# A change to a kernel

A Trainium2 kernel in raw Bass. Each change is traced through the code before it is run; then its result is given, and at the end why.

## The inputs

From the reference program:

~~~python
D_MODEL = 1024
BATCH = 1
SEQ = 256
DEPTH = 2
CHUNK = 64
Q_BLOCK = 128
HEAD_DIM = 64
H_SPARSE = 8
H_FOX = 8
H_IDX = 8
D_IDX = 64
TOPK_MAX = 256
ROPE_THETA = 500000.0
ROT_DIM = HEAD_DIM // 4
ROT_DIM_IDX = D_IDX // 4
D_FF = 2816
CONV_W = 3
N_BRANCH = 2
EPS = 1e-6
NEG_INF = -1e30
W_SPARSE = H_SPARSE * HEAD_DIM
W_FOX = H_FOX * HEAD_DIM
IN_SPLITS = (W_SPARSE, HEAD_DIM, HEAD_DIM, H_IDX * D_IDX, D_IDX, H_IDX,
             W_FOX, W_FOX, W_FOX, H_FOX, N_BRANCH * D_MODEL)
N_IN = W_SPARSE + 2 * HEAD_DIM + H_IDX * D_IDX + D_IDX + H_IDX + 3 * W_FOX + H_FOX + N_BRANCH * D_MODEL
N_BRANCH_2 = 5
BRANCH_W = D_MODEL // 4
HG_HEADS = 4
HG_DK = BRANCH_W // HG_HEADS
HG_CHUNK = 64
CONF_K = 31
SC_K = 3
AT_HEADS = 4
AT_KV_HEADS = 2
AT_HD = BRANCH_W // AT_HEADS
AT_BLOCK = 128
AT_WINDOW = 128
REL_BUCKETS = 32
REL_MAX_DIST = 128
MEM_LEN = 256
MEM_HEADS = 4
MEM_HD = BRANCH_W // MEM_HEADS
IN_WIDTH = sum(IN_COLS)
F32 = jnp.float32
_drawn_inputs = setup_inputs
def setup_inputs(seed=0):
    out = dict(first_inputs(seed))
    for name, value in second_inputs(seed + 1).items():
        if name != "x":
            out[name + "_2"] = value
    return out
def setup_inputs(seed=0):
    import zlib
    import numpy as np
    out = dict(_drawn_inputs(seed))
    spreads = {}
    factors = {'conf_dw_b_2': 10.362,
     'conf_ln_b_2': 18.98,
     'attn_sink_2': 39.475,
     'mem_norm_2': 8.0,
     'hg_lb_logits_2': 7.636,
     'hg_onorm_2': 4.532,
     'conf_ln_g_2': 7.125,
     'rel_bias_2': 4.856}
    for name, (base, spread) in spreads.items():
        noise = np.random.default_rng([zlib.crc32(name.encode()), seed]).standard_normal(out[name].shape)
        drawn = base * np.exp(spread * noise) if base else spread * noise
        out[name] = jnp.asarray(drawn.astype(out[name].dtype))
    for name, factor in factors.items():
        out[name] = (out[name] * factor).astype(out[name].dtype)
    return out
~~~

## The kernel

This version passes the check below. Parts that the changes do not touch are left out, as marked.

~~~python
from contextlib import ExitStack
import numpy as np
import concourse.bass as bass
from concourse import mybir
F32 = mybir.dt.float32
F32R = mybir.dt.float32r
I32 = mybir.dt.int32
U8 = mybir.dt.uint8
ACT = mybir.ActivationFunctionType
ALU = mybir.AluOpType
AX_X = mybir.AxisListType.X
P = 128
S = 256
D = 1024
# ... lines 15 to 20 left out
DH = 64
N_Q, N_IDX, N_FOX = 8, 8, 8
FF = 2816
KF = FF // P
# ... lines 25 to 28 left out
OQF, OKF, OVF, OF, OG = 1224, 1736, 2248, 2760, 2768
BW = 256
OFF2 = dict(hq=0, hff=256, hfb=512, hi=768, hz=1024, ca=1280, cb=1536, cz=1792, sb=2048, sc=2304, sv=2560,
            sz=2816, aq=3072, ak=3328, av=3456, az=3584, mq=3840, mz=4096)
CONF_K, SC_K = 31, 3
BUCKETS, MAX_DIST, WINDOW = 32, 128, 128
GATED = 5
RING = 5
# ... lines 37 to 43 stand in the diff
    return h, h + 2
class Bank:
    def __init__(self, n):
        self.bank, self.free, self.taken, self.ready = n % BANKS, n // BANKS, n // BANKS + 1, None
class Step:
    def __init__(self, kind, subs, first, l=None, t=None, j=None, i=None, k=None, n=None, v=None, W=None,
                 H=None, q=None, a=None, hs=None, g=None, e=None, ps=None, psb=None, what=None, name=None,
                 src=None, after=None, prev=None, mode=None, hn=None, which=None, chunk=None, part=None,
                 eng=None, nv=None, np_=None, atts=None, pair=None, grp=None, turned=None, hp=None, slot=None,
                 values=None, norms=None, tp=None, pvs=None, base=None, br=None, other=None, scale=None,
                 lag=None, dir=None, prevn=None, k0=None, k1=None, ys=None, gate=None, sc_taken=None,
# ... lines 55 to 58 left out
        self.ps, self.psb, self.what, self.name, self.src, self.after, self.prev = ps, psb, what, name, src, after, prev
# ... lines 60 to 62 left out
        self.scale, self.lag, self.dir, self.prevn, self.k0, self.k1, self.ys = scale, lag, dir, prevn, k0, k1, ys
        self.gate, self.sc_taken, self.last_ready, self.group = gate, sc_taken, last_ready, group
class Plan:
    def __init__(self):
        self.steps, self.chunks, self.blocks = [], [], []
# ... lines 68 to 80 left out
    def filled(self, b):
        self.n_ready += 1
        b.ready = self.n_ready
    def full_bank(self):
        b = self.bank()
        self.filled(b)
        return b
    def matrix(self, tiles):
        subs = [s for t in tiles for s in t]
        subs += [None] * (-len(subs) % (2 * SUB))
        base = len(self.blocks)
        for i in range(0, len(subs), SUB):
            self.blocks.append(subs[i:i + SUB])
            self.block_last.append(None)
            if i % (2 * SUB) == 0:
                self.chunks.append(("w", base + i // SUB))
            self.block_chunk.append(len(self.chunks) - 1)
        out, n = [], 0
        for t in tiles:
            out.append([(base + (n + i) // SUB, (n + i) % SUB) for i in range(len(t))])
            n += len(t)
        return out
    def together(self, steps):
        for st in steps:
            st.group = steps
        return steps
    def add(self, kind, subs=(), **more):
        st = Step(kind, list(subs), self.first, **more)
        if st.subs:
            for b, _ in st.subs:
                self.block_last[b] = st.last_ready
            b, o = st.subs[-1]
            self.first = b + 1 if o == SUB - 1 else b
        self.steps.append(st)
        return st
def tile_cols(name, lead, pieces, rows=D, row0=0):
    return [(name, lead, row0 + k * P, pieces) for k in range(rows // P)]
def plan():
    p = Plan()
    def fm(kind, tile, **more):
        b = p.full_bank()
        return p.add(kind, subs=tile, ps=b, last_ready=b.ready, **more)
    def plain(name, lead, c0, n, rows=D):
        return p.matrix([tile_cols(name, lead, [(c0 + P * j, P)], rows) for j in range(n)])
    state = dict(parts=[], summed=None)
    def mod(l, g, part):
        p.chunks.append(("mod", (l, g, part)))
        st = p.add("mod", chunk=len(p.chunks) - 1, l=l, g=g, part=part, ps=p.full_bank())
        state["parts"].append(st.ps)
# ... lines 130 to 132 left out
    def reduce_mod():
        if state["summed"]:
            l, g = state["summed"]
            p.add("modred", ps=p.full_bank(), l=l, g=g, after=state["parts"])
            state.update(summed=None, parts=[])
    def some_mod(n=1):
        reduce_mod()
        for _ in range(min(n, len(queue))):
            l, g, part = queue.pop(0)
            mod(l, g, part)
    def att(name, l, t, H, W, slot, after, values):
# ... lines 144 to 146 left out
        for hp in range(H // 2):
            b = p.full_bank()
# ... lines 149 to 152 left out
    def att_out(c, mid=None):
        mid = list(mid or [])
        H = c["H"]
        norms = p.counts["norm"]
        tps = []
        def tp(hp):
            b = p.full_bank()
            n = p.count("tp")
            tps.append(p.add("tp", hp=hp, ps=b, n=n, **c))
            state[("L", c["slot"])] = b
        def pv(hp):
            p.add("pv", hp=hp, norms=norms, after=c["values"] if hp == 0 else [], n=p.count("pv"), tp=tps[hp], **c)
        tp(0)
        for hp in range(1, H // 2):
            tp(hp)
            if mid:
                mid.pop(0)()
            pv(hp - 1)
        if mid:
            mid.pop(0)()
        pv(H // 2 - 1)
        for f in mid:
            f()
        p.add("no", pvs=p.counts["pv"], **c)
# ... lines 177 to 180 left out
    def stats(after, src, tiles=None):
# ... lines 182 to 191 left out
    def norm(kind, after, src, i=None, rooted=False, **more):
# ... lines 193 to 207 left out
    for l in range(L1):
# ... lines 209 to 256 left out
        gates = []
# ... lines 258 to 277 left out
        att_out(s1, [gate, gate, gate])
        ots.append(att_turn(s0, 0))
        gate()
        ots.append(att_turn(s1, 0))
        gate()
        for q in range(4):
            ya = p.matrix([tile_cols("w_branch_a", l, [(P * (2 * q + i), P)], 512) for i in range(2)] +
                          [tile_cols("w_branch_b", l, [(P * (2 * q + i), P)], 512) for i in range(2)])
            for i in range(2):
                u = fm("y1", ya[i], j=2 * q + i, br=0, l=l, after=ots)
                fm("y1", ya[2 + i], j=2 * q + i, br=1, l=l, other=u.ps, n=p.count("y1"))
# ... lines 289 to 293 left out
        def out1(j):
            wos.append(fm("wo1", wo[j], j=j, l=l))
            return wos[j].ps
        made = stats([], "x", out1)
        p.together(wos[:3])
# ... lines 299 to 302 left out
        for j in range(KF):
            t = p.matrix([tile_cols("w_up", l, [(P * j, P)]), tile_cols("w_up", l, [(FF + P * j, P)])])
            a = p.full_bank()
            b = p.full_bank()
            last_up = p.add("up", prev=last_up if j else None, subs=t[0] + t[1], last_ready=b.ready, ps=a, psb=b,
                            j=j, l=l, n=p.count("up"))
            ups.append(last_up)
            if j == 1:
                p.together(ups[:2])
# ... lines 312 to 317 left out
        dn = p.matrix([tile_cols("w_down", l, [(P * j, P)], FF) for j in range(KD)])
        early = []
        if l == L1 - 1:
            mem_stats = stats(None, "mem")
            early = [fm("dn", dn[j], j=j, l=l).ps for j in range(3)]
            norm("mem", None, "mem", mem_stats, l=0)
        def down(j):
            if j < len(early):
                return early[j]
            ps = fm("dn", dn[j], j=j, l=l).ps
# ... lines 328 to 331 left out
    plan2(p, fm, plain, norm, stats, att, att_out, att_turn, x_stats)
    return p
def plan2(p, fm, plain, norm, stats, att, att_out, att_turn, x_stats):
    order = ("sc", "at", "mem", "cf", "hg")
    number = dict(hg=0, cf=1, sc=2, at=3, mem=4)
    def two(name, l, c0):
        return plain(name, l, c0, 2)
    def token_tiles(tiles, n, **more):
        us = []
        for t in range(NT):
            b = p.full_bank()
            p.add("tm", subs=[s for x in tiles for s in x] if t == NT - 1 else [], ps=b, last_ready=b.ready, t=t,
                  pair=tiles[0][0][0], n=n, q=0, **more)
            us.append(b)
        return us
    k0, v0 = two("w_mem_kv_2", 0, 0), two("w_mem_kv_2", 0, BW)
    kv_taken = [[st.ps for st in p.together([fm("p2", k0[j], what="mk", j=j, l=0, src="mem") for j in range(2)])]]
    norm("final", None, "x", x_stats, l=0)
    kv_taken[0] += token_tiles(v0, 2, what="mv", l=0, src="mem")
    first = stats([("xn", k + 1) for k in range(KD)], "x")
    p.add("load_bias", l=0, after=None)
    norm("mem2", None, "mem", -1, rooted=True, l=1)
    norm("gain", None, "x", first, l=0)
    k1, v1 = two("w_mem_kv_2", 1, 0), two("w_mem_kv_2", 1, BW)
    kv_taken.append([st.ps for st in p.together([fm("p2", k1[j], what="mk", j=j, l=1, src="mem") for j in range(2)])])
    kv_taken[1] += token_tiles(v1, 2, what="mv", l=1, src="mem")
    state = dict(z=None, lag=False, br=[None] * 4, brn=[0] * 4)
    hgo = [None]
    def z(name, l, proj, after, scale):
        for j in range(2):
            b = p.full_bank()
            n = p.count("z")
            st = p.add("z", subs=proj[j], ps=b, last_ready=b.ready, name=name, j=j, l=l, n=n, after=after[j],
                       slot=2 * order.index(name) + j, scale=scale, prev=state["z"], lag=state["lag"])
            state.update(z=st, lag=True)
    def zend(l):
        p.add("zend", l=l, prev=state["z"])
        state["lag"] = False
    points = []
    def point():
        if points:
            for f in points.pop(0):
                f()
    def gates(name, l):
        i = order.index(name)
        n = number[name]
        g = [tile_cols("w_gate_2", (l, n), [(P * j, P)]) for j in range(KD)]
        w = [tile_cols("w_branch_2", (l, n), [(P * j, P)], BW) for j in range(KD)]
        t = p.matrix(g[:4] + w[:4] + g[4:] + w[4:])
        gt = []
        for half in range(2):
# ... lines 383 to 389 stand in the diff
                           ys=p.counts["z"], n=p.count("br"), gate=gt[4 * half + j])
                state["br"][j], state["brn"][j] = b, p.counts["br"]
            point()
# ... lines 393 to 436 stand in the diff
        p.add("hgf", l=l, after=hf)
        hq = [fm("p2", u[4 + j], what="hq", j=j, l=l, src="h").ps for j in range(2)]
        p.add("hgscan", l=l)
        hv = token_tiles(u[6:8], 2, what="hv", l=l, src="h")
        sc_taken = []
        def hgs(v):
            def add():
                st = p.add("hgs", l=l, v=v, e=[p.full_bank() for _ in range(2)], after=[])
                sc_taken.extend(st.e)
            return add
        def hgd(v):
# ... lines 448 to 455 stand in the diff
            b = p.full_bank()
            hgo[0] = b
# ... lines 458 to 484 stand in the diff
            p.add("load_bias", l=l + 1, after=hgo[0])
        wo = plain("w_out_2", l, 0, KD)
        wos = []
        def out2(j):
            wos.append(fm("wo2", wo[j], j=j, l=l, i=p.counts["norm"] - 1))
            return wos[j].ps
        made = stats([], "z", out2)
        p.together(wos[:3])
        norm("z", None, "z", made, l=l)
        x_after = [("xz", l * KD + k + 1) for k in range(KD)]
def schedule():
# ... lines 496 to 501 left out
    for st in p.steps:
        st.upto = min(st.first + SPLIT, len(p.blocks)) - 1 if begun else 1 if st.kind == "norm" else -1
        while n <= st.upto:
            if p.block_chunk[n] not in order:
                order.append(p.block_chunk[n])
            n += 1
        if st.kind == "mod":
            order.append(st.chunk)
        begun = begun or st.kind == "norm"
    place = {c: i for i, c in enumerate(order)}
    p.chunks = [p.chunks[c] for c in order]
    p.block_chunk = [place[c] for c in p.block_chunk]
    for st in p.steps:
# ... lines 515 to 517 left out
def small_layout():
    at, n = {}, 0
    def put(name, width):
        nonlocal n
        at[name] = (n, n + width)
# ... lines 523 to 534 left out
    for l in range(L2):
# ... lines 536 to 540 left out
        put(("dww", l), 2 * CONF_K)
        put(("dwb", l), 2)
# ... lines 543 to 547 left out
    return at, n
SM, N_SM = small_layout()
def const_layout():
    at, n = {}, 0
    for name, width in (("ident", P), ("blocks", P), ("upto", P), ("one", 2 * P), ("zero", P), ("causal", P),
                        ("inv_freq", 8), ("sel_rhs", 2), ("sel_lhs", 16), ("eps", 1)):
        at[name] = (n, n + width)
        n += width
    return at, n
# ... lines 557 to 566 left out
def constants():
# ... lines 568 to 572 left out
    put("blocks", (i[:, None] // DH == i[None, :] // DH))
# ... lines 574 to 596 left out
def lay_out(a):
# ... lines 598 to 600 left out
    for c, (kind, what) in enumerate(p.chunks):
# ... lines 602 to 606 left out
        for h in range(2):
            for i, sub in enumerate(p.blocks[what + h]):
# ... lines 609 to 614 left out
                at = (h * SUB + i) * P
# ... lines 616 to 658 left out
    def inc(self, ins):
        self.n += 1
        return ins.then_inc(self.sem, 1)
# ... lines 662 to 667 left out
def program(nc, weights, small, const, levels, buckets, far, x_t, mem_t, pos, scratch, out):
    p = schedule()
    ctx = ExitStack()
    with ctx:
        def sb(name, shape, dt=F32):
# ... lines 673 to 675 left out
        ring = [sb(f"ring{i}", [P, 2 * SUB * P]) for i in range(RING)]
        WH = sb("w_hi", [P, SPLIT, SUB, P], F32R)
        WL = sb("w_lo", [P, SPLIT, SUB, P], F32R)
        x = sb("x", [P, KD, S])
        XH = sb("h_hi", [P, KD, S], F32R)
        XL = sb("h_lo", [P, KD, S], F32R)
        hb = sb("h_val", [P, KD, S])
        modacc = sb("modacc", [P, 4, 256])
        co = sb("co", [P, N_CO])
        sm = sb("sm", [P, N_SM])
        lev = sb("lev", [P, 7, P], U8)
        modv = sb("modv", [P, L1, 6, KD])
        cpad = sb("c_wide", [P, KD, 32])
        gp = sb("gain", [P, L1, 2, KD])
        mean2 = sb("mean2", [P, S])
        guess = sb("guess", [P, S])
        rsq = sb("rsq", [P, S])
        trig = sb("trig", [P, 2, NT, 8])
        stats8 = sb("stats8", [P, 6, 2, 8])
        lbv = sb("lbv", [P, 8, 4])
        nsink = sb("nsink", [P, L2, 4])
        base = -(-nc.sbuf_base // 32) * 32
        end = nc.sbuf_usable_end
        def place(name, shape, off, dt=F32):
            size = int(np.prod(shape[1:])) * (1 if dt == U8 else 4)
            assert base + off + size <= end, (name, base + off + size - end)
            return nc.alloc_sbuf_tensor_at(name, shape, dt, offset=base + off)
        R = place("rot", [P, NT, 20, DH], 0)
        lhs16 = place("lhs16", [16, 8, S], 0)
        OH = place("o_hi", [P, 8, S], 0, F32R)
        Va = place("v_a", [P, NT, DH], 10240)
# ... lines 707 to 738 left out
        av = place("act_val", [P, 3, S], 2 * KF * 1024 + 9216)
# ... lines 740 to 742 left out
        ctmp = place("ctmp", [P, 2, S], 24576)
# ... lines 744 to 750 left out
        PT2 = place("probs_t2", [P, 2, 512], 44032)
        rsqm = place("rsq_mem", [P, S], 57344)
        posb = place("pos_bias", [P, NT, 4, S], 48128)
        ypre = {"mem": place("y_mem", [P, 2, S], 56320), "at": place("y_at", [P, 2, S], 58368)}
        hq = place("hg_q", [P, 2, S], 34816)
        hk = place("hg_k", [P, 2, 2, S], 36864)
        hv = place("hg_v", [P, NT, BW], 40960)
        hc = place("hg_cum", [P, 2, 2, 258], 43008)
# ... lines 759 to 765 stand in the diff
        macc = place("macc", [P, KD, S], 64768)
        memt = place("mem_x", [P, KD, S], 64768)
        thz, yv = modacc[:, 0:2, :], modacc[:, 2:4, :]
        line = place("line", [P, 4, 512], 64768)
        bkt = place("bucket_of", [BUCKETS, 512], 48384)
        fart = place("far_of", [P, 512], 50432)
        levf = place("levels_f", [P, 7 * P], 54528)
# ... lines 773 to 776 left out
        bank = [ctx.enter_context(nc.psum_tensor(f"bank{b}", [P, 512], F32)) for b in range(BANKS)]
# ... lines 778 to 840 left out
        conf_conv = sem("conf_conv_done")
# ... lines 842 to 864 left out
        def ss(name, i=0, n=1):
            return sm[:, SM[name][0] + i:SM[name][0] + i + n]
        ident, ones, one2 = cc("ident"), co[:, CO["one"][0]:CO["one"][0] + P], cc("one")
        blocks64, upto1 = cc("blocks"), co[:, CO["upto"][0]:CO["upto"][0] + 2 * P]
        def lo_of(b):
            pool = (b + 1) // POOL_EVERY
# ... lines 871 to 931 left out
        def _(sp):
# ... lines 933 to 949 left out
        def _(pe):
# ... lines 951 to 1076 left out
            def lg(st):
                to = claim(st.ps)
                q, k, _ = heads_q(st)
# ... lines 1080 to 1098 left out
            def pv(st):
# ... lines 1100 to 1104 left out
                _, _, v = heads_q(st)
# ... lines 1106 to 1135 left out
            def p2(st):
# ... lines 1137 to 1144 left out
            def z(st):
                from_h(st)
# ... lines 1147 to 1153 left out
            def lnsum(st):
                to = claim(st.ps)
                pe.wait_ge(ln_sq if st.i else conf_conv, st.l + 1)
                src = ctmp if st.i else cc_
                pe.matmul(to[:, 0:S], ones, src[:, 0, :], start=True, stop=False)
                pe.matmul(to[:, 0:S], ones, src[:, 1, :], start=False, stop=True).then_inc(ready, 1)
            def hgs(st):
                if st.v < 0:
                    pe.wait_ge(k_ready, st.l + 1)
                    for u in st.after:
                        wait_taken(pe, u)
                else:
                    pe.wait_ge(qk_ready, 8 * st.l + 8 - st.v)
                q, k = factors(st)
                if st.v < 0:
                    q = hq
                for e, u in enumerate(st.e):
                    to = claim(u)
                    half = slice(DH * e, DH * e + DH)
                    for g in range(2):
                        for s in range(NT):
                            t = 1 - s if st.v == 7 else s
                            m = pe.matmul(to[:, (2 * g + s) * P:(2 * g + s + 1) * P], k[half, g, s * P:s * P + P],
                                          q[half, g, t * P:t * P + P], start=True, stop=True)
                    m.then_inc(ready, 1)
# ... lines 1179 to 1197 left out
            do = dict(setup=setup, root=root, norm=norm, mod=mod, modred=modred, tm=tm, tr=tr,
                      cum=cum, idx=idx, qkf=from_h, gate1=from_h, lg=lg, tp=tp, pv=pv, ot=ot, y1=y1, wo1=wo1, up=up,
                      dn=dn, p2=p2, sv=from_h, cb=from_h, hf=from_h, z=z, gate2=from_h, br=br, wo2=wo2, lnsum=lnsum,
                      hgs=hgs, hgo=hgo, hgn=hgn)
# ... lines 1202 to 1205 left out
        def _(act):
# ... lines 1207 to 1225 left out
            def stat(st):
# ... lines 1227 to 1234 left out
                if st.after is None:
                    act.wait_ge(x_in if st.src == "x" else mem_in, 16)
# ... lines 1237 to 1240 left out
                act.activation(hb[:, st.k, :], src_of(st.src)[:, st.k, :], ACT.Square).then_inc(sq_done, 1)
            def root(st):
                act.preload_act_table_set("natural_log_exp_and_others")
                act.wait_ge(sums_ready, st.i + 1)
                act.activation(guess[:], sums[:, 0:S], ACT.Ln, scale=1.0 / D, bias=cc("eps")).then_inc(ln_done, 1)
                act.wait_ge(ln_done, st.i + 1)
                act.activation(guess[:], guess[:], ACT.Exp, scale=-0.5).then_inc(guess_done, 1)
# ... lines 1248 to 1267 left out
            def tm(st):
# ... lines 1269 to 1271 left out
                if st.what in ("qi", "qa"):
                    h = 4 * st.q + (10 if st.what == "qa" else 0)
                    m = act.activation(R[:, t, h:h + 4, :], f[:, 0:256].rearrange("p (h d) -> p h d", d=DH), ACT.Copy,
                                       scale=0.125 if st.what == "qa" else 1.0)
# ... lines 1276 to 1278 left out
                elif st.what == "vf":
                    m = act.activation(Vf[:, t, st.q * 256:st.q * 256 + 256], f[:, 0:256], ACT.Copy)
                else:
                    kk = f[:, 0:2 * DH].rearrange("p (h d) -> p h d", d=DH)
                    act.activation(R[:, t, 8:19:10, :], kk, ACT.Copy)
                    act.activation(R[:, t, 9:20:10, :], kk, ACT.Copy)
                    act.activation(Va[:, t, :], f[:, 2 * DH:3 * DH], ACT.Copy)
                    m = act.activation(wf[:, t, :], f[:, 3 * DH:3 * DH + 16], ACT.Copy)
                m.then_inc(taken[st.ps.bank], 1)
            def decay(st):
                act.wait_ge(f_abs, st.l + 1)
                act.activation(fln[:], fab[:], ACT.Exp, scale=-1.0).then_inc(f_exp, 1)
                act.wait_ge(f_exp, st.l + 1)
                act.activation(fln[:], fln[:], ACT.Ln, bias=1.0).then_inc(f_log, 1)
            def idx(st):
# ... lines 1294 to 1296 left out
                act.activation(relu[:, st.n % 2, :].rearrange("p (e w) -> p e w", e=2)[:, :, 0:st.W],
                               bank[st.ps.bank][:].rearrange("p (e w) -> p e w", e=2)[:, :, 0:st.W], ACT.Relu,
                               scale=0.125).then_inc(taken[st.ps.bank], 1)
# ... lines 1300 to 1305 left out
            def qkf(st):
                wait_ready(act, st.ps)
                to = qf if st.what == "q" else kf
                act.activation(to[:, st.j, :], bank[st.ps.bank][:, 0:S], ACT.Copy,
                               scale=0.125 if st.what == "q" else 1.0).then_inc(taken[st.ps.bank], 1)
            def gate1(st):
# ... lines 1312 to 1314 left out
                act.activation(sig[:, st.j, :], bank[st.ps.bank][:, 0:S], ACT.Tanh,
                               scale=0.5).then_inc(taken[st.ps.bank], 1)
# ... lines 1317 to 1335 left out
            def ot(st):
                wait_ready(act, st.ps)
                n = st.H // 2
                if st.H == 4:
                    act.activation(ypre[{"mem": "mem", "win": "at"}[st.name]][:, :, st.t * P:st.t * P + P],
# ... lines 1341 to 1346 left out
            def y1(st):
                if st.br:
                    act.wait_ge(y_sum, st.n + 1)
                    act.activation(MH[:, st.j, :], ysum[:, 4 + st.j % 2, :], ACT.Copy, scale=0.5).then_inc(m_hi, 1)
            def up_tanh(prev):
                wait_taken(act, prev.ps)
                j = prev.j
                act.activation(th[:, j % 3, :], up_a[:, j % 3, :], ACT.Tanh, scale=0.5).then_inc(tanh_done, 1)
            def up_hi(l, j):
                n = l * KF + j
                act.wait_ge(glu, n + 1)
                act.activation(AH[:, j, :], av[:, j % 3, :], ACT.Copy).then_inc(a_hi, 1)
            def up(st):
                for u, to, c in ((st.ps, up_a, st.j), (st.psb, up_b, KF + st.j)):
                    wait_ready(act, u)
                    act.activation(to[:, st.j % 3, :], bank[u.bank][:, 0:S], ACT.Identity,
                                   scale=ss(("conv_w", st.l, 2), c), bias=ss(("conv_b", st.l), c)).then_inc(tap, 1)
# ... lines 1364 to 1374 left out
            def load_bias(st):
                if st.after is not None:
                    wait_ready(act, st.after)
                else:
                    act.wait_ge(x_norm, KD)
                for t in range(NT):
                    src = bass.AP(scratch, 2 * P - 1 - t * P, [[4 * 512 - 1, P], [512, 4], [1, S]])
                    act.dma_start(posb[:, t], src).then_inc(bias_in, 16)
            def p2(st):
# ... lines 1384 to 1395 stand in the diff
                act.activation(EX[:, st.dir, st.j, :], bank[st.ps.bank][:, 0:S], ACT.Exp,
                               scale=-1.0).then_inc(taken[st.ps.bank], 1)
            def z_hi(prev):
                act.wait_ge(y_val, prev.n + 1)
                act.activation(YH[:, prev.slot, :], yv[:, prev.n % 2, :], ACT.Copy).then_inc(y_hi, 1)
            def z(st):
                wait_ready(act, st.ps)
                act.activation(thz[:, st.n % 2, :], bank[st.ps.bank][:, 0:S], ACT.Tanh, scale=0.5).then_inc(z_tanh, 1)
                if st.lag:
                    z_hi(st.prev)
            def zend(st):
                z_hi(st.prev)
            def gate2(st):
# ... lines 1409 to 1411 left out
                act.activation(sig2[:, st.j % 4, :], bank[st.ps.bank][:, 0:S], ACT.Tanh,
                               scale=0.5).then_inc(taken[st.ps.bank], 1)
            def m2_high(l, j):
                act.wait_ge(macc_done, (l * GATED + GATED - 1) * KD + j + 1)
                act.activation(YH[:, j, :], macc[:, j, :], ACT.Copy, scale=0.5).then_inc(m2_hi, 1)
# ... lines 1417 to 1421 left out
            def wo2(st):
# ... lines 1423 to 1427 left out
                act.activation(macc[:, st.j, :], f, ACT.Copy, scale=ss(("npost", st.l), st.j)).then_inc(
                    taken[st.ps.bank], 1)
            def lnsum(st):
                wait_taken(act, st.ps)
                if st.i == 0:
                    act.activation(ctmp[:], cc_[:], ACT.Square).then_inc(ln_sq, 1)
                else:
                    act.activation(guess[:], mean2[:], ACT.Ln).then_inc(ln_log, 1)
                    act.wait_ge(ln_log, st.l + 1)
                    act.activation(guess[:], guess[:], ACT.Exp, scale=-0.5).then_inc(ln_guess, 1)
            def lnend(st):
                act.wait_ge(ln_n, st.l + 1)
                act.activation(ctmp[:], cc_[:], ACT.Tanh, scale=0.5).then_inc(ln_tanh, 1)
            def hgf(st):
# ... lines 1442 to 1444 left out
                for i in range(4):
                    v = EX[:, i // 2, i % 2, :]
                    m = act.activation(v, v, ACT.Ln, bias=1.0, scale=lbv[:, st.l, i:i + 1])
# ... lines 1448 to 1451 left out
            def hgd(st):
                act.wait_ge(e_diff, st.n + 1)
                e = EX[:].rearrange("p d g s -> p (d g s)").rearrange("p (b r h) -> p b r h", r=2, h=1 << st.v)
                act.activation(e[:, :, 0], e[:, :, 0], ACT.Exp, scale=-1.0)
# ... lines 1456 to 1459 left out
            def hgn(st):
# ... lines 1461 to 1463 left out
                act.activation(hb[:, 6:8, :], hb[:, 6:8, :], ACT.Exp, scale=-0.5).then_inc(hg_guess, 1)
            do = dict(setup=setup, mod=mod, stat=stat, root=root, norm=norm, tm=tm, decay=decay, idx=idx, tr=tr,
                      qkf=qkf, gate1=gate1,
                      ex=ex, tp=tp, ot=ot, y1=y1, up=up, upend=upend, load_bias=load_bias, p2=p2, cb=cb, hf=hf, z=z,
                      zend=zend, gate2=gate2, br=br, m2end=m2end, wo2=wo2, lnsum=lnsum, lnend=lnend, hgf=hgf, hgscan=hgscan,
                      hgd=hgd, hgo=hgo, hgn=hgn)
            for st in p.steps:
# ... lines 1471 to 1477 left out
        def _(ve):
# ... lines 1479 to 1483 left out
            ve.tensor_copy(cpad[:, :, 0], ss("c", 0, KD)).then_inc(c_ready, 1)
            def split_to(n):
                while split[0] <= n:
                    b = split[0]
                    if b % POOL_EVERY != POOL_EVERY - 1:
# ... lines 1489 to 1494 left out
            def step(ins):
                own.inc(ins)
                own.wait()
            def bounds():
                lb = [ss(("lb", l), 0, 4) for l in range(L2)]
                step(tt(lbv[:, 6, :], lb[0], lb[1], ALU.max))
# ... lines 1501 to 1567 left out
            def norm(st):
                if st.hn is not None:
                    v, hi, lo, rs, gain = output_of(st)
                    src = src_of(st.src)
# ... lines 1572 to 1648 left out
            def idx(st):
                wait_taken(ve, st.ps)
                for e, h in enumerate(pair_heads(st.hp)):
                    src = relu[:, st.n % 2, e * S:e * S + st.W]
                    w = wis[:, st.t, h:h + 1]
                    to = score[:, st.t, 0:st.W]
                    if st.hp == 0 and e == 0:
                        ve.tensor_scalar(to, src, w, None, ALU.mult).then_inc(scored, 1)
                    else:
                        ve.wait_ge(scored, 2 * st.n + e)
                        ve.scalar_tensor_tensor(to, src, w, to, ALU.mult, ALU.add).then_inc(scored, 1)
            def topk(st):
                W, t = st.W, st.t
                sc = score[:, t, 0:W]
# ... lines 1663 to 1718 left out
            def no(st):
                ve.wait_ge(exped, st.hs + st.H)
                if st.name == "win":
                    ve.wait_ge(sink_exp, 2 * st.l + st.t + 1)
                    step(tt(stats8[:, 2, st.a % 2, 0:4], stats8[:, 2, st.a % 2, 0:4], stats8[:, 4, st.a % 2, 0:4],
                            ALU.add))
                step(ve.reciprocal(stats8[:, 3, st.a % 2, 0:st.H], stats8[:, 2, st.a % 2, 0:st.H]))
                ve.wait_ge(pv_done, st.pvs)
                n = st.H * DH
                tt(out_of(st)[:, st.a % 2, 0:n].rearrange("p (h d) -> p h d", d=DH),
                   sums[:, 0:n].rearrange("p (h d) -> p h d", d=DH),
                   stats8[:, 3, st.a % 2, 0:st.H, None].broadcast_to([P, st.H, DH]),
                   ALU.mult).then_inc(o_norm, 1)
            def ot(st):
# ... lines 1733 to 1738 left out
                at = (slice(None), slice(st.base, st.base + n), slice(st.t * P, st.t * P + P))
                tt(OL[at], bank[st.ps.bank][:, 0:n * P].rearrange("p (j q) -> p j q", q=P), OH[at].bitcast(F32),
# ... lines 1741 to 1767 left out
            def up_glu(l, j):
                n = l * KF + j
                ve.wait_ge(tanh_done, n + 1)
                step(ve.scalar_tensor_tensor(th[:, j % 3, :], th[:, j % 3, :], 1.0, up_a[:, j % 3, :], ALU.add, ALU.mult))
                ve.scalar_tensor_tensor(av[:, j % 3, :], th[:, j % 3, :], 0.5, up_b[:, j % 3, :], ALU.mult,
                                        ALU.mult).then_inc(glu, 1)
            def up_lo(l, j):
                ve.wait_ge(a_hi, l * KF + j + 1)
                tt(AL[:, j, :], av[:, j % 3, :], AH[:, j, :].bitcast(F32), ALU.subtract).then_inc(a_lo, 1)
            def up(st):
                for i, (u, to, c) in enumerate(((st.ps, up_a, st.j), (st.psb, up_b, KF + st.j))):
# ... lines 1779 to 1781 left out
                    step(ve.scalar_tensor_tensor(v[:, 1:S], f[:, 0:S - 1], ss(("conv_w", st.l, 1), c), v[:, 1:S],
                                                 ALU.mult, ALU.add))
                    ve.scalar_tensor_tensor(v[:, 2:S], f[:, 0:S - 2], ss(("conv_w", st.l, 0), c), v[:, 2:S],
# ... lines 1785 to 1793 left out
            def sv(st):
# ... lines 1795 to 1800 left out
                tt(cvpad[:, st.j, 1:S + 1], ctmp[:, st.j, :], bank[st.ps.bank][:, 0:S], ALU.mult).then_inc(
                    taken[st.ps.bank], 1)
            def sconv(st):
# ... lines 1804 to 1806 left out
                for k in range(SC_K):
                    for g in range(2):
                        w = ss(("scw", st.l), 2 * k + g)
                        if k == 0:
                            own.inc(ve.tensor_scalar(ctmp[:, g, :], cvpad[:, g, 0:S], w, None, ALU.mult))
                        else:
                            own.inc(ve.scalar_tensor_tensor(ctmp[:, g, :], cvpad[:, g, k:k + S], w, ctmp[:, g, :],
                                                            ALU.mult, ALU.add))
                    own.wait()
                step(tt(sbv[:], sbv[:], ctmp[:], ALU.mult))
            def cb(st):
                wait_taken(ve, st.ps)
                wait_taken(ve, st.a)
# ... lines 1820 to 1826 stand in the diff
                    for g in range(2):
                        w = ss(("dww", st.l), 2 * k + g)
# ... lines 1829 to 1843 stand in the diff
                if st.i == 0:
                    own.wait()
                    ve.wait_ge(conf_conv, st.l + 1)
                    own.inc(ve.scalar_tensor_tensor(cc_[:, 0, :], f, -1.0 / BW, cc_[:, 0, :], ALU.mult, ALU.add))
                    ve.scalar_tensor_tensor(cc_[:, 1, :], f, -1.0 / BW, cc_[:, 1, :], ALU.mult,
                                            ALU.add).then_inc(taken[st.ps.bank], 1)
                    wait_taken(ve, st.ps)
# ... lines 1851 to 1854 left out
            def newton(t, m, g, r):
                step(tt(t, g, g, ALU.mult))
                step(ve.scalar_tensor_tensor(t, t, -0.5, m, ALU.mult, ALU.mult))
                step(ve.scalar_tensor_tensor(r, t, 1.5, g, ALU.add, ALU.mult))
            def lnend(st):
                ve.wait_ge(ln_guess, st.l + 1)
                newton(rsq[:], mean2[:], guess[:], rsq[:])
                for g in range(2):
                    own.inc(ve.scalar_tensor_tensor(cc_[:, g, :], cc_[:, g, :], ss(("lng", st.l), g), rsq[:], ALU.mult,
                                                    ALU.mult))
                own.wait()
                own.inc(ve.tensor_scalar(cc_[:, 0, :], cc_[:, 0, :], ss(("lnb", st.l), 0), None, ALU.add))
                ve.tensor_scalar(cc_[:, 1, :], cc_[:, 1, :], ss(("lnb", st.l), 1), None, ALU.add).then_inc(ln_n, 1)
                ve.wait_ge(ln_tanh, st.l + 1)
                own.wait()
                step(ve.scalar_tensor_tensor(cc_[:], ctmp[:], 1.0, cc_[:], ALU.add, ALU.mult))
            def hgf(st):
# ... lines 1872 to 1887 left out
            def hgd(st):
# ... lines 1889 to 1891 left out
                for d in range(2):
                    c = hc[:, 1 - d]
                    at = c[:, :, d:d + S].rearrange("p g (b w) -> p g b w", w=2 * h)
                    mid = c[:, :, 0:S].rearrange("p g (b w) -> p g b w", w=2 * h)[:, :, :, h:h + 1]
                    m = tt(EX[:, d].rearrange("p g (b w) -> p g b w", w=2 * h), at,
# ... lines 1897 to 1900 left out
            def hgm(st):
# ... lines 1902 to 1904 left out
                own.inc(tt(halves(q, 0, h, h), halves(EX[:], 0, 2 * S + h, h), halves(hq[:], 0, h, h), ALU.mult))
                tt(halves(k, 0, h, h), halves(EX[:], 2 * S, h, h), halves(hk[:], 0, 2 * S + h, h),
                   ALU.mult).then_inc(qk_ready, 1)
            def hgs(st):
                own.wait()
                for e, u in enumerate(st.e):
                    wait_ready(ve, u)
                    f = bank[u.bank][:].rearrange("p (a t) -> p a t", t=P)
                    if st.v < 0:
                        m = ve.tensor_copy(SC[:, e].rearrange("p g s t -> p (g s) t"), f)
                    elif st.v == 7:
                        m = ve.tensor_copy(SX[:, e].rearrange("p g s t -> p (g s) t"), f)
                    else:
                        m = ve.copy_predicated(SC[:, e].rearrange("p g s t -> p (g s) t"),
                                               lev[:, st.v:st.v + 1, :].broadcast_to([P, 4, P]), f)
                    m.then_inc(taken[u.bank], 1)
                    wait_taken(ve, u)
# ... lines 1922 to 1926 left out
            def hgn(st):
                wait_ready(ve, st.ps)
                ve.tensor_scalar(hb[:, 4:6, :].rearrange("p g s -> p (g s)"), bank[st.ps.bank][:], 1.0 / DH, EPS,
# ... lines 1930 to 1933 left out
                step(ve.scalar_tensor_tensor(hb[:, 0:2, :], hb[:, 0:2, :], ss(("onorm", st.l)), EX[:, 1], ALU.mult,
# ... lines 1935 to 1939 left out
            def z(st):
                if st.lag:
                    z_lo(st.prev)
                for u in st.after:
                    wait_taken(ve, u)
                src = {"mem": ypre["mem"], "at": ypre["at"], "sc": sbv, "cf": cc_, "hg": hb}[st.name][:, st.j, :]
                ve.wait_ge(z_tanh, st.n + 1)
                ve.scalar_tensor_tensor(thz[:, st.n % 2, :], thz[:, st.n % 2, :], 1.0, bank[st.ps.bank][:, 0:S], ALU.add,
                                        ALU.mult).then_inc(taken[st.ps.bank], 1)
                wait_taken(ve, st.ps)
                ve.scalar_tensor_tensor(yv[:, st.n % 2, :], thz[:, st.n % 2, :], st.scale, src, ALU.mult,
                                        ALU.mult).then_inc(y_val, 1)
            def zend(st):
                z_lo(st.prev)
# ... lines 1954 to 1968 left out
                    ve.scalar_tensor_tensor(g, g, 1.0, f, ALU.add, ALU.mult).then_inc(taken[st.ps.bank], 1)
                    if st.i == GATED - 1 and st.j:
                        m2_low(st.l, st.j - 1)
                    wait_taken(ve, st.ps)
                    tt(macc[:, st.j, :], macc[:, st.j, :], g, ALU.add).then_inc(macc_done, 1)
            def m2end(st):
                m2_low(st.l, KD - 1)
# ... lines 1976 to 1982 stand in the diff
                if late:
                    do[st.kind](st)
                split_to(st.upto)
                if st.kind in do and not late:
                    do[st.kind](st)
        @block.gpsimd
        def _(po):
            own = Chain(po, gps)
            split = [0]
            def split_to(n):
                while split[0] <= n:
                    b = split[0]
                    if b % POOL_EVERY == POOL_EVERY - 1:
# ... lines 1996 to 1999 left out
            def step(ins):
                own.inc(ins)
                own.wait()
            def norm(st):
# ... lines 2004 to 2007 left out
                src = src_of(st.src)
                for k in range(KV, KD):
                    step(po.tensor_tensor(v[:, k, :], src[:, k, :], rs[:], ALU.mult))
# ... lines 2011 to 2020 left out
            for st in p.steps:
# ... lines 2022 to 2027 left out
def kernel(**inputs):
# ... lines 2029 to 2034 left out
    scratch = nc.dram_tensor("scratch", (P, 4, 512), F32, kind="Internal")
# ... lines 2036 to 2039 left out
~~~

## The check

Each version is built for the chip and then run in the instruction-level simulator with its race detector on. The run must end, and the outputs must be finite and agree with the reference within bounds. A version can fail by a data race, a semaphore race, a deadlock, NaN or inf, wrong values, a read of memory that it has not written, or a refusal by the build. The simulator fills memory that was never written with NaN and refuses most reads of bytes that still belong to an earlier tile.

## Change 1, to the kernel above

~~~diff
--- before.py
+++ after.py
@@ -37,7 +37,7 @@
 SPLIT = 6
 BANKS = 7
 SUB = 8
-POOL_EVERY = 2
+POOL_EVERY = 1 << 20
 POOL_KT = 1
 def pair_heads(hp):
     h = 4 * (hp // 2) + hp % 2
@@ -383,7 +383,8 @@
             for j in range(4):
                 gt.append(fm("gate2", t[8 * half + j], j=4 * half + j, l=l, prev=state["br"][j],
                              prevn=state["brn"][j]).ps)
-            point()
+                if j == 1:
+                    point()
             for j in range(4):
                 b = p.full_bank()
                 st = p.add("br", subs=t[8 * half + 4 + j], ps=b, last_ready=b.ready, i=i, j=4 * half + j, l=l,
@@ -393,44 +394,60 @@
     for l in range(L2):
         if l:
             norm("gain", x_after, src="x", l=l)
-        blk = [tile_cols("w_in_2", l, [(OFF2["mq"] + P * j, P)]) for j in range(2)]
-        blk += [tile_cols("w_in_2", l, [(OFF2["aq"] + P * j, P)]) for j in range(2)]
-        blk += [tile_cols("w_in_2", l, [(OFF2["ak"] + DH * j, DH)] * 2) for j in range(2)]
-        blk += [tile_cols("w_in_2", l, [(OFF2["av"], P)])]
-        blk += [tile_cols("w_in_2", l, [(OFF2["sb"] + P * j, P)]) for j in range(2)]
-        blk += [tile_cols("w_in_2", l, [(OFF2["sc"] + P * j, P)]) for j in range(2)]
-        blk += [tile_cols("w_in_2", l, [(OFF2["sv"] + P * j, P)]) for j in range(2)]
-        for c in ("mz", "sz", "az", "ca", "cb"):
-            blk += [tile_cols("w_in_2", l, [(OFF2[c] + P * j, P)]) for j in range(2)]
-        t = p.matrix(blk)
-        mq = [st.ps for st in p.together([fm("p2", t[j], what="mq", j=j, l=l, src="h") for j in range(2)])]
+        def in_tiles(c, n=2):
+            return [tile_cols("w_in_2", l, [(OFF2[c] + P * j, P)]) for j in range(n)]
+        ak_tiles = [tile_cols("w_in_2", l, [(OFF2["ak"] + DH * j, DH)] * 2) for j in range(2)]
+        by_name = [("mq", in_tiles("mq")), ("ca", in_tiles("ca")), ("cb", in_tiles("cb")), ("aq", in_tiles("aq")),
+                   ("ak", ak_tiles), ("av", in_tiles("av", 1))]
+        by_name += [(c, in_tiles(c)) for c in ("sb", "sc", "sv", "mz", "sz", "az")]
+        made_tiles = p.matrix([tile for _, tiles in by_name for tile in tiles])
+        t = {}
+        for c, tiles in by_name:
+            t[c], made_tiles = made_tiles[:len(tiles)], made_tiles[len(tiles):]
+        taps = [(k, min(k + 3, CONF_K)) for k in range(0, CONF_K, 3)]
+        def conv(n=1):
+            for _ in range(min(n, len(taps))):
+                k0, k1 = taps.pop(0)
+                p.add("cconv", l=l, k0=k0, k1=k1)
+        def filled(f):
+            def both():
+                conv()
+                f()
+            return both
+        mq = [st.ps for st in p.together([fm("p2", t["mq"][j], what="mq", j=j, l=l, src="h") for j in range(2)])]
         a0 = att("mem", l, 0, 4, S, 0, mq + kv_taken[l], kv_taken[l])
-        aq = [fm("p2", t[2 + j], what="aq", j=j, l=l, src="h").ps for j in range(2)]
+        cau = [fm("p2", t["ca"][j], what="ca", j=j, l=l, src="h").ps for j in range(2)]
+        for j in range(2):
+            fm("cb", t["cb"][j], j=j, l=l, a=cau[j])
+        aq = [fm("p2", t["aq"][j], what="aq", j=j, l=l, src="h").ps for j in range(2)]
         a1 = att("mem", l, 1, 4, S, 1, mq, [])
-        ak = [fm("p2", t[4 + j], what="ak", j=j, l=l, src="h").ps for j in range(2)]
-        av = token_tiles([t[6]], 1, what="av", l=l, src="h")
+        conv()
+        ak = [fm("p2", t["ak"][j], what="ak", j=j, l=l, src="h").ps for j in range(2)]
+        av = token_tiles(t["av"], 1, what="av", l=l, src="h")
+        conv()
         scs = []
-        fills = [lambda c=c, i=i, j=j: scs.append(fm("p2", t[i + j], what=c, j=j, l=l, src="h"))
-                 for c, i in (("sb", 7), ("sc", 9)) for j in range(2)]
+        fills = [filled(lambda c=c, j=j: scs.append(fm("p2", t[c][j], what=c, j=j, l=l, src="h")))
+                 for c in ("sb", "sc") for j in range(2)]
         att_out(a0, fills[:2])
         w0 = att("win", l, 0, 4, S, 0, aq + ak, av)
+        conv()
         o0 = att_turn(a0, 0)
         att_out(a1, fills[2:])
         w1 = att("win", l, 1, 4, S, 1, aq, av)
+        conv()
         o1 = att_turn(a1, 0)
         scu, sbu = scs[2:], scs[:2]
         svu = []
-        att_out(w0, [lambda j=j: svu.append(fm("sv", t[11 + j], j=j, l=l, after=[scu[j].ps]).ps) for j in range(2)])
+        att_out(w0, [filled(lambda j=j: svu.append(fm("sv", t["sv"][j], j=j, l=l, after=[scu[j].ps]).ps))
+                     for j in range(2)])
         p.add("sconv", l=l, after=svu + [u.ps for u in sbu])
-        z("mem", l, t[13:15], [(o0, o1)] * 2, 0.5)
+        z("mem", l, t["mz"], [(o0, o1)] * 2, 0.5)
         q0 = att_turn(w0, 0)
-        att_out(w1, [lambda: z("sc", l, t[15:17], [()] * 2, 0.5)])
+        conv()
+        att_out(w1, [lambda: z("sc", l, t["sz"], [()] * 2, 0.5)])
         q1 = att_turn(w1, 0)
-        z("at", l, t[17:19], [(q0, q1)] * 2, 0.5)
+        z("at", l, t["az"], [(q0, q1)] * 2, 0.5)
         zend(l)
-        cau = [fm("p2", t[19 + j], what="ca", j=j, l=l, src="h").ps for j in range(2)]
-        for j in range(2):
-            fm("cb", t[21 + j], j=j, l=l, a=cau[j])
         hg = [tile_cols("w_in_2", l, [(OFF2[c] + P * j, P)]) for c in ("hff", "hfb", "hq", "hi") for j in range(2)]
         u = p.matrix(hg)
         hf = [fm("hf", u[2 * i + j], dir=i, j=j, l=l).ps for i in range(2) for j in range(2)]
@@ -448,8 +465,6 @@
             return lambda: p.add("hgd", l=l, v=v, n=p.count("hgd"))
         def hgm(v):
             return lambda: p.add("hgm", l=l, v=v, n=p.count("hgm"))
-        def conv(k0, k1):
-            return lambda: p.add("cconv", l=l, k0=k0, k1=k1)
         def ln(i):
             return lambda: p.add("lnsum", l=l, i=i, ps=p.full_bank(), n=p.count("lnsum"))
         def hg_out():
@@ -458,27 +473,32 @@
             p.add("hgo", l=l, ps=b, after=hv, sc_taken=sc_taken)
         def hg_norm():
             p.add("hgn", l=l, ps=p.full_bank(), n=p.count("hgn"))
-        steps = [[] for _ in range(20)]
-        steps[0].append(lambda: p.add("hgs", l=l, v=-1, e=[p.full_bank() for _ in range(2)], after=hq))
-        for i, v in enumerate(range(7, -1, -1)):
+        def last_taps():
+            conv(len(taps))
+            p.add("cfin", l=l)
+        steps = [[] for _ in range(16)]
+        begin = (0, 1, 3, 4, 6, 7, 9, 10)
+        for i, v in zip(begin, range(7, -1, -1)):
             steps[i].append(hgd(v))
             steps[i + 1].insert(0, hgm(v))
-            steps[i + 2].insert(0, hgs(v))
-        for i, (k0, k1) in enumerate(((0, 6), (6, 11), (11, 16), (16, 21), (21, 26), (26, CONF_K))):
-            steps[i].append(conv(k0, k1))
-        steps[7].append(ln(0))
-        steps[8].append(ln(1))
-        steps[9].append(lambda: p.add("lnend", l=l))
-        steps[10].append(hg_out)
-        steps[11].append(hg_norm)
-        points.extend(steps[:12])
+        steps[0].append(lambda: p.add("hgs", l=l, v=-1, e=[p.full_bank() for _ in range(2)], after=hq))
+        for i, v in zip(begin, range(7, -1, -1)):
+            steps[i + 2].append(hgs(v))
+        steps[1].append(last_taps)
+        steps[2].append(ln(0))
+        steps[5].append(ln(1))
+        steps[8].append(lambda: p.add("lnend", l=l))
+        steps[13].append(hg_out)
+        steps[14].append(hg_norm)
+        points.extend(steps)
         gates("sc", l)
         gates("at", l)
         gates("mem", l)
         z("cf", l, two("w_in_2", l, OFF2["cz"]), [()] * 2, 0.25)
+        zend(l)
+        gates("cf", l)
         z("hg", l, two("w_in_2", l, OFF2["hz"]), [()] * 2, 0.5)
         zend(l)
-        gates("cf", l)
         gates("hg", l)
         p.add("m2end", l=l)
         if l + 1 < L2:
@@ -759,7 +779,9 @@
         SC = place("hg_near", [P, 2, 2, 2, P], 47136)
         SX = place("hg_far", [P, 2, 2, 2, P], 51232)
         EX = place("hg_exp", [P, 2, 2, S], 55328)
-        upad = place("conf_in", [P, 2, 288], 59424)
+        upad = place("conf_in", [P, 2, 288], 64768)
+        cacc = place("conf_acc", [P, 2, S], 67072)
+        cth = place("conf_tanh", [P, 2, S], 69120)
         cvpad = place("sc_in", [P, 2, 288], 60416)
         cc_ = place("conf_out", [P, 2, S], 61728)
         sbv = place("sc_b", [P, 2, S], 62720)
@@ -1384,12 +1406,12 @@
                 wait_ready(act, st.ps)
                 j = st.j
                 to = {"mk": mkT[:, st.l, j, :], "mq": mqT[:, j, :], "aq": aqT[:, j, :], "ak": akT[:, j, :],
-                      "sb": sbv[:, j, :], "sc": ctmp[:, j, :], "ca": cc_[:, j, :], "hq": hq[:, j, :]}[st.what]
+                      "sb": sbv[:, j, :], "sc": ctmp[:, j, :], "ca": cacc[:, j, :], "hq": hq[:, j, :]}[st.what]
                 act.activation(to, bank[st.ps.bank][:, 0:S], ACT.Copy,
                                scale=0.125 if st.what in ("mq", "aq") else 1.0).then_inc(taken[st.ps.bank], 1)
             def cb(st):
                 wait_ready(act, st.ps)
-                act.activation(ctmp[:, st.j, :], bank[st.ps.bank][:, 0:S], ACT.Tanh, scale=0.5).then_inc(
+                act.activation(cth[:, st.j, :], bank[st.ps.bank][:, 0:S], ACT.Tanh, scale=0.5).then_inc(
                     taken[st.ps.bank], 1)
             def hf(st):
                 wait_ready(act, st.ps)
@@ -1820,7 +1842,7 @@
                 if st.j == 0:
                     own.inc(ve.memset(upad[:, :, 0:15], 0.0))
                     own.inc(ve.memset(upad[:, :, S + 15:S + 30], 0.0))
-                step(ve.scalar_tensor_tensor(upad[:, st.j, 15:S + 15], ctmp[:, st.j, :], 1.0, cc_[:, st.j, :], ALU.add,
+                step(ve.scalar_tensor_tensor(upad[:, st.j, 15:S + 15], cth[:, st.j, :], 1.0, cacc[:, st.j, :], ALU.add,
                                              ALU.mult))
             def cconv(st):
                 for k in range(st.k0, st.k1):
@@ -1829,15 +1851,15 @@
                         if own.n >= 2:
                             ve.wait_ge(vec, own.n - 1)
                         if k == 0:
-                            own.inc(ve.tensor_scalar(cc_[:, g, :], upad[:, g, 0:S], w, None, ALU.mult))
+                            own.inc(ve.tensor_scalar(cacc[:, g, :], upad[:, g, 0:S], w, None, ALU.mult))
                         else:
-                            own.inc(ve.scalar_tensor_tensor(cc_[:, g, :], upad[:, g, k:k + S], w, cc_[:, g, :],
+                            own.inc(ve.scalar_tensor_tensor(cacc[:, g, :], upad[:, g, k:k + S], w, cacc[:, g, :],
                                                             ALU.mult, ALU.add))
+            def cfin(st):
                 own.wait()
-                if st.k1 == CONF_K:
-                    own.inc(ve.tensor_scalar(cc_[:, 0, :], cc_[:, 0, :], 0.5, ss(("dwb", st.l), 0), ALU.mult, ALU.add))
-                    ve.tensor_scalar(cc_[:, 1, :], cc_[:, 1, :], 0.5, ss(("dwb", st.l), 1), ALU.mult,
-                                     ALU.add).then_inc(conf_conv, 1)
+                own.inc(ve.tensor_scalar(cc_[:, 0, :], cacc[:, 0, :], 0.5, ss(("dwb", st.l), 0), ALU.mult, ALU.add))
+                ve.tensor_scalar(cc_[:, 1, :], cacc[:, 1, :], 0.5, ss(("dwb", st.l), 1), ALU.mult,
+                                 ALU.add).then_inc(conf_conv, 1)
             def lnsum(st):
                 wait_ready(ve, st.ps)
                 f = bank[st.ps.bank][:, 0:S]
@@ -1976,7 +1998,7 @@
             do = dict(setup=setup, modred=modred, root=root, norm=norm, stat=stat, rope=rope, decay=decay,
                       cum=cum, decay2=decay2,
                       idx=idx, topk=topk, lg=lg, ex=ex, tp=tp, no=no, ot=ot, y1=y1, wo1=wo1, dn=dn, up=up, upend=upend,
-                      sv=sv, sconv=sconv, cb=cb, cconv=cconv, lnsum=lnsum, lnend=lnend, hgf=hgf,
+                      sv=sv, sconv=sconv, cb=cb, cconv=cconv, cfin=cfin, lnsum=lnsum, lnend=lnend, hgf=hgf,
                       hgscan=hgscan, hgd=hgd, hgm=hgm, hgs=hgs, hgo=hgo, hgn=hgn, z=z, zend=zend, br=br, m2end=m2end)
             for st in p.steps:
                 late = st.kind in ("wo1", "dn") and st.j >= KD - 2
~~~

### Trace

1. The diff, hunk by hunk.
   - `POOL_EVERY` goes from 2 to `1 << 20`: which engine makes the low halves of the weights.
   - `gates`: the first `point()` of each half moves inside the gate loop, after `j == 1`.
   - Input part: tiles come by name; `ca`/`cb` are issued early; conv taps are cut into threes and spread; `zend` placement is kept.
   - `conv` moves; `last_taps` adds leftover taps and a new step `cfin`; 16 point lists replace 12; `z("hg")` moves after `gates("cf")`, with an extra `zend`.
   - Layout: `upad` moves to 64768; new `cacc` at 67072 and `cth` at 69120.
   - ACT `p2` writes `ca` into `cacc`; ACT `cb` writes `cth`; VE `cb` reads both.
   - `cconv` accumulates in `cacc`; `cfin` scales `cacc` into `cc_` and increments `conf_conv`; the VE table gains `cfin`.

2. `POOL_EVERY`. On VE, `b % POOL_EVERY != POOL_EVERY - 1` is true for b = 0, 1, 2 and every block below 1048575, so VE splits all of them. On Pool the equality never holds. `lo_of(b)` starts from `(b + 1) // POOL_EVERY`, which is 0 for all these blocks. Its last lines are left out; the printed part agrees with zero Pool splits.

3. Tap count. `range(0, 31, 3)` gives 11 pieces, the last being (30, 31). Calls to `conv` before the gates: after `a1` 1, after `av` 2, two fills of `a0` 4, after `w0` 5, two fills of `a1` 7, after `w1` 8, two fills of `w0` 10, after `q0` 11. Hence `taps` is empty when `last_taps` runs, `conv(0)` adds nothing, and only `cfin` is added there. `upad` is finished with before the gates.

4. First writes of the new names. `cacc` is filled by ACT `p2` for `ca`, j = 0 and 1; `cth` by ACT `cb`. VE `cb` executes `wait_taken(ve, st.ps)` and `wait_taken(ve, st.a)` before reading both, and j = 0 memsets columns 0..14 and 271..285 of `upad`. Tap k reads `k:k + S`, at most 30..285. Nothing unwritten is read. Tap 0 overwrites `cacc` after both `cb` steps have read it with `step`, which waits. This place closes.

5. Byte ranges of the layout, in offsets from the same base:
   - `upad`: 2·288·4 = 2304, so 64768..67072.
   - `cacc`: 2048 bytes, 67072..69120.
   - `cth`: 69120..71168.
   - `macc = place("macc", [P, KD, S], 64768)`: 8·1024 bytes, 64768..72960.
   All three lie inside `macc`, so space does not grow. Question: is `macc` live while they are? `macc[:, j, :]` occupies 64768 + 1024j. j = 2 is 66816..67840, j = 3 is 67840..68864, and j = 4 is 68864..69888. `cacc` therefore shares bytes with j = 2, 3 and 4.

6. When `macc` is written. `br` on VE contains `tt(macc[:, st.j, :], macc[:, st.j, :], g, ALU.add).then_inc(macc_done, 1)` for the accumulating case. The code for the first branch is left out, but `m2_high` waits for `(l * GATED + GATED - 1) * KD + j + 1`, so each of the five branches contributes eight `macc_done` increments, the first included. Also, the accumulating form needs a first value at `macc[:, j]`. So `br` with i = 0 stores into `macc`. `order` is ("sc", "at", "mem", "cf", "hg"), so i = 0 is `gates("sc")`, the first gates call.

7. When `cfin` runs. `points.extend(steps)` comes just before `gates("sc", l)`, with no leftovers: five gates calls of four points make 20 pops against 16 lists. Trip half = 0:
   - gate2 j = 0, 1, then `point()` pops `steps[0]`: hgd(7) and hgs(-1).
   - gate2 j = 2, 3.
   - `br` j = 0, 1, 2, 3, storing `macc` 64768..68864.
   - `point()` pops `steps[1]`: hgm(7), hgd(6), then `last_taps`, hence `cfin`.
   So `cfin` follows four `br` steps in the VE program. The VE loop delays only `wo1` and `dn`, so this order holds on the engine.

8. What `cfin` reads. Its line is `own.inc(ve.tensor_scalar(cc_[:, 0, :], cacc[:, 0, :], 0.5, ...))`. `cacc[:, 0]` is 67072..68096: bytes up to 67840 now hold `macc` j = 2 and the rest `macc` j = 3. `cacc[:, 1]` is 68096..69120: bytes to 68864 hold `macc` j = 3, and only the last 256 bytes (64 tokens) still hold the convolution. Almost the whole convolution result is replaced by the gated `sc` branch. The overwriting is by program order on one engine, so it happens on every schedule.

9. Is it a race instead? `br` and `cfin` are both on VE. The Trainium skill's page on VectorE says that the drain does not make a same-engine read-after-write safe and that a semaphore or an intervening op does. Here hgm(7) runs in between and starts an instruction with `own.inc`; hgd(6) follows; `cfin` begins with `own.wait()`, covering that later VE instruction. ScalarE/VectorE queues are strict FIFO, as the PSUM page states. The read is thus held behind a later instruction's increment. The printed lines show no unordered pair, although the waits inside the first-branch `br` are left out.

10. Effect. The values are finite products of tanh gates and projections. `lnsum` and `lnend` normalise `cc_`, so no overflow arises from it. `z("cf")` then multiplies this into the `cf` branch, and `gates("cf")` adds it into `macc`. `conf_ln_g_2` is enlarged by 7.125, so the normalised wrong signal is not negligible. The same happens for l = 1.

11. Remaining places. `cc_` (61728..63776) overlaps `sbv` (62720..64768), but `z("sc")` has read `sbv` before the gates, and `cfin` writes only behind its `own.wait()`, which covers a VE instruction later than that read. `lnend` is at point 8, inside `gates("mem")`, before `z("cf")`. `hgn` is at point 14, inside `gates("cf")`, before `z("hg")`. The `zend` before `gates("cf")` resets `lag`, so `z("hg")` does not process the previous slot twice. After hgs(-1) at point 0, hgs(7) to hgs(0) run at points 2, 3, 5, 6, ..., 12, each after its hgm. No deadlock shows in the printed lines.

12. Weighing. The certain fault is `cfin` reading `cacc` after `br` j = 2, 3 of the first branch has stored `macc` over it, on every schedule and with finite data. A race report on that same pair is possible but less likely. The forecast is finite, wrong outputs.

Verdict before the run: it gives wrong values (chance of passing: 4 in 100).

### Result

The version read memory that it had not written, or went out of bounds.

~~~text
RuntimeError: Attempt to read data for sbuf tensor conf_acc_109 (id: 91) accessed memory that's potentially conflicting with
  - macc_114 (line 722, 
~~~

## Trying a fix

Step 8 found this: the message's `conf_acc_109` is `cacc`, read by `cfin` once `br` has stored into `macc_114` over it; the message is cut after line 722. The repair is to finish that read before `gates("sc", l)`, where all the taps are already issued.

~~~diff
--- before.py
+++ after.py
@@ -485,5 +485,5 @@
         for i, v in zip(begin, range(7, -1, -1)):
             steps[i + 2].append(hgs(v))
-        steps[1].append(last_taps)
+        last_taps()
         steps[2].append(ln(0))
         steps[5].append(ln(1))
~~~

`cfin` now precedes every `macc` store of its layer, and `cacc` has no later reader. `cc_` becomes live before the gates, as it was in the passing kernel, whose `ca` steps filled it before `hf`; `z("sc")` has read the overlapping `sbv` by then. No bank, semaphore count or byte is added. The remaining risk is a second fault in the new point order or in layer 1, which the stop hid. Chance of passing: 85 in 100.

The patched version passed the check.

The run confirms that the refused read is gone and that the outputs, made through both layers, agree with the reference within bounds in the simulator; nothing was run on a chip. The patch cures the fault: `cfin` now runs before the first `point()`. It gives up `cfin`'s place among the gate steps. By the printed order `steps[0]`, popped before the first `br`, would also serve. That the first branch stores `macc` remains an inference from left-out lines.

## Why change 1 failed

The deciding rule is the check's own: the simulator refuses most reads of bytes that another tile has taken over.

Before the change the convolution ran from `upad` at 59424..61728 into `cc_` at 61728..63776, all below the start of `macc` at 64768, so its taps could stand among the gates.

A chip would likely be harmed too: `cfin` and the printed accumulating store to `macc` are on VectorE in this program order, and the first-branch store, whose lines are left out, is inferred to be there as well, so `cfin` would take the gated `sc` branch for convolution sums (not run).

The trace in hindsight. The trace reached the place, but step 12 misnamed the outcome: "The forecast is finite, wrong outputs." Steps 8 and 10 followed the arithmetic past the read, as if the simulator would deliver the bytes of `macc` under the name `conf_acc`. It was assumed without checking that the read is allowed. The check says that the simulator "refuses most reads of bytes that still belong to an earlier tile". `cacc` and `macc` are two separate `place` names over the same bytes, and step 8 had already shown `macc` to be the last writer. Those lines together gave a refused read, met before any output could be compared.

These numbers of steps 3, 7 and 8 stand on recount: eleven `conv` calls, 20 points against 16 lists, 256 bytes left over, `cfin` after `br` j = 3. The race weighed in step 12 is not what was reported, and the patched version showed no second fault behind the first. Step 7 also misread one detail: the `late` test delays no step, it runs the last `wo1` and `dn` steps before `split_to` instead of after it; the order of steps that step 7 drew still holds.

To carry over. When two buffers are placed over the same bytes, find for each read of one the last write to those bytes before it in program order. If that write was made under the other name, this simulator refuses most such reads, before any value is compared.
